# A change to a kernel

A Trainium2 kernel in raw Bass. Each change is traced through the code before it is run; then its result is given, and at the end why.

## The inputs

From the reference program:

~~~python
D_MODEL = 1024
BATCH = 1
SEQ = 256
DEPTH = 2
N_EVEN = (DEPTH + 1) // 2
N_ODD = DEPTH // 2
N_Q_HEADS = 8
N_KV_HEADS = 2
HEAD_DIM = 64
Q_GROUP = N_Q_HEADS // N_KV_HEADS
WINDOW = 128
ATTN_BLOCK = 128
ALIBI_MAX = 8.0
CONV_WIDTH_B = D_MODEL // 2
CONV_GROUPS_B = 8
CONV_K_B = 3
Q_DIM = N_Q_HEADS * HEAD_DIM
KV_DIM = N_KV_HEADS * HEAD_DIM
EVEN_IN = Q_DIM + 2 * KV_DIM + 3 * CONV_WIDTH_B
EVEN_MIX = Q_DIM + CONV_WIDTH_B
EVEN_SPLITS = (Q_DIM, Q_DIM + KV_DIM, Q_DIM + 2 * KV_DIM, Q_DIM + 2 * KV_DIM + CONV_WIDTH_B, Q_DIM + 2 * KV_DIM + 2 * CONV_WIDTH_B)
LRU_WIDTH = D_MODEL
LRU_HEADS = 8
LRU_HEAD_DIM = LRU_WIDTH // LRU_HEADS
CONV_K_C = 4
LRU_C = 8.0
D_FF = (D_MODEL * 7) // 2
N_EXPERTS = 8
TOP_K = 2
MOE_BLOCK = 128
NORM_EPS = 1e-6
NEG_INF = -1e30
ROPE_THETA = 10000.0
Q_BLOCK = 128
BIG = 1e9
NSA_HEADS = 8
NSA_KV_GROUPS = 2
NSA_HEADS_PER_GROUP = NSA_HEADS // NSA_KV_GROUPS
CMP_BLOCK = 32
CMP_STRIDE = 16
CMP_HIDDEN = 256
SLC_BLOCK = 64
SLC_TOPK = 16
def setup_inputs(seed=0):
    out = dict(first_inputs(seed))
    for name, value in second_inputs(seed + 1).items():
        if name != "x":
            out[name + "_2"] = value
    return out
def setup_inputs(seed=0):
    import zlib
    import numpy as np
    out = dict(_drawn_inputs(seed))
    spreads = {}
    factors = {'hy_q_gain': 6.118,
     'hy_k_gain': 2.854,
     'rg_gate_a_b': 50.456,
     'rg_gate_x_b': 28.748,
     'cmp_pos_k_2': 32.298,
     'cmp_pos_v_2': 3.238,
     'diff_lk1_2': 5.555,
     'diff_lk2_2': 8.0,
     'sgu_norm_2': 7.964,
     'b_merge_2': 8.0,
     'hy_sinks': 8.0,
     'diff_subln_2': 2.954}
    for name, (base, spread) in spreads.items():
        noise = np.random.default_rng([zlib.crc32(name.encode()), seed]).standard_normal(out[name].shape)
        drawn = base * np.exp(spread * noise) if base else spread * noise
        out[name] = __import__('jax').numpy.asarray(drawn.astype(out[name].dtype))
    for name, factor in factors.items():
        out[name] = (out[name] * factor).astype(out[name].dtype)
    return out
~~~

## The kernel

This version passes the check below. Parts that the changes do not touch are left out, as marked.

~~~python
import math
from contextlib import ExitStack
import concourse.bass as bass
import numpy as np
from concourse import mybir
SEQ, D, KT = 256, 1024, 8
F_DENSE, F_SECOND, F_EXPERT, EXPERTS = 3584, 2816, 3584, 8
COLS = [("norm", 64), ("qk_gain", 2), ("hy_conv", 12), ("rg_conv", 32), ("rg_cb", 8), ("rg_ab", 8),
        ("rg_xb", 8), ("rg_lam", 8), ("router", 64), ("pos_kv", 64), ("cmp_w2", 512), ("b_merge", 48),
        ("sgu_b", 8), ("subln", 2)]
CONSTS = [("ident", 128), ("triu", 128), ("iota", 128), ("block", 8), ("cmp01", 32), ("cmpadd", 32),
          ("freq", 32)]
# ... lines 13 to 27 left out
    at, out = 0, {}
# ... lines 29 to 49 left out
    def at(self, name, *key):
        if not self.walked and (name, key) not in self.value:
            return self.sem(name), 1
        other, n = self.value[name, key]
        return self.sem(other), n
# ... lines 55 to 63 left out
    def wait_ge(self, sem, value):
        if self.passed.get(sem.num, 0) < value:
            self.passed[sem.num] = value
            if self.real is not None:
                self.real.wait_ge(sem, value)
    def matmul(self, *a, **k):
        return self.real.matmul(*a, **k) if self.real else WALK
# ... lines 71 to 90 left out
    def memset(self, *a):
        return self.real.memset(*a) if self.real else WALK
# ... lines 93 to 116 left out
def two_block_kernel(nc, A, out):
# ... lines 118 to 122 left out
    COL, ncols = places(COLS)
    CON, ncons = places(CONSTS)
    ctx = ExitStack()
    with ctx:
        sg = Signals(lambda name: ctx.enter_context(nc.semaphore(name)))
        mark, at, now, also = sg.mark, sg.at, sg.now, sg.also
        class Area:
            def __init__(self, at, tag):
                self.at, self.tag = at, tag
            def __call__(self, name, shape, dtype=F32):
# ... lines 133 to 135 left out
                t = nc.alloc_sbuf_tensor_at(f"{self.tag}_{name}", shape, dtype, offset=self.at)
# ... lines 137 to 147 left out
        cst = low("cst", [128, ncons])
        col = low("col", [128, ncols])
# ... lines 150 to 155 left out
        ones = low("ones", [128, 128])
# ... lines 157 to 172 left out
        def c(name):
            a, b = CON[name]
            return cst[:, a:b]
        def k(name, lo=0, n=None):
            a, b = COL[name]
            return col[:, a + lo:(b if n is None else a + lo + n)]
        bank = [ctx.enter_context(nc.psum_tensor(f"ps{i}", [128, 512], F32)) for i in range(8)]
        ACC, AB, TR = bank[0:4], bank[4:6], bank[6:8]
        ident = c("ident")
# ... lines 182 to 221 left out
        w = A["hy_w_in"][0]
# ... lines 223 to 227 left out
        for i in (2, 3, 0, 1):
            add(f"hy.o.{i}", rows_of(A["hy_w_out"][0], 256 * i, 256 * i + 256, 0, D))
        swiglu_units("f0", F_DENSE, A["ffn_w_gate"][0], A["ffn_w_up"][0], A["ffn_w_down"][0])()
        w = A["rg_w_in"][0]
        pair("rg.x0", w, 1024, 512)
        turned_pair("rg.x1", w, 1536)
        add("rg.y0.0", rows_of(w, 0, D, 0, 256))
        add("rg.g", A["rg_gates"].rearrange("h i j -> i h j"), False)
        add("rg.y0.1", rows_of(w, 0, D, 256, 512))
        turned_pair("rg.y1", w, 512)
        for i in range(4):
            add(f"rg.o.{i}", rows_of(A["rg_w_out"][0], 256 * i, 256 * i + 256, 0, D))
        last_down = None
        for e in range(EXPERTS):
            last_down = swiglu_units(f"e{e}", F_EXPERT, A["moe_w_gate"][0, e], A["moe_w_up"][0, e],
                                     A["moe_w_down"][0, e], last_down)
        last_down()
        for l in range(2):
            w = A["w_in_2"][l]
# ... lines 247 to 249 left out
            for i in range(2):
                for n in ("k", "v"):
                    add(f"s{l}.c{n}.{i}", rows_of(A[f"cmp_{n}_w1_2"][l], 1024 * i, 1024 * i + 1024, 0, 256), False)
            for n, f0 in (("qb", 1304), ("kb", 1816), ("vb", 2328), ("u", 2840), ("v", 3352)):
                pair(f"s{l}.{n}", w, f0, 512)
            for i in range(6):
                turned_pair(f"s{l}.m{i}", A["w_merge_2"][l], 512 * i)
            for n in "acb":
                for i in range(2):
                    add(f"s{l}.b{n}.{i}", rows_of(A[f"w_branch_{n}_2"][l], 0, 512, 512 * i, 512 * i + 512))
            for i in range(4):
                add(f"s{l}.o.{i}", rows_of(A["w_out_2"][l], 256 * i, 256 * i + 256, 0, D))
            swiglu_units(f"s{l}.f", F_SECOND, A["w_ffn1_2"][l], A["w_ffn3_2"][l], A["w_ffn2_2"][l])()
# ... lines 263 to 279 left out
        def sync_weights(e, first, last):
            for u in units[first:last]:
                if u.before is None:
                    for s in u.slot.opened:
                        e.wait_ge(*at(*s))
                elif u.before.split:
                    e.wait_ge(*at("lo", u.before.name, 1))
                else:
                    e.wait_ge(*at("used", u.before.name))
                e.dma_start(u.raw, u.src).then_inc(sg.sem(f"raw{u.slot.i}"), 16)
        def load(e, name, dst, src):
            e.dma_start(dst, src).then_inc(*mark(f"d_{name}", "in", by=16))
# ... lines 292 to 312 left out
        def hi_after(e, name):
            hi_to(e, next_of(name))
        def lo_after(e, name, half=1):
            lo_to(e, next_of(name), half)
# ... lines 317 to 327 left out
        def turn4(e, key, srcs, *freed):
            p = turn_bank(e, key, *freed)
            for i, s in enumerate(srcs):
                t = e.transpose(p[:, i * 128:i * 128 + 128], s, ident[0:s.shape[0], 0:s.shape[0]])
# ... lines 332 to 358 left out
            def go(self, e, tb, a=0, b=KT):
                for q in range(a, b):
                    if q == 0:
                        open_bank(e, 4 + tb, *[(*f, tb) for f in self.freed])
                    u, j = self.tiles[q]
                    s = slice(128 * tb, 128 * tb + 128)
                    e.wait_ge(*at("hTl", self.i, tb, q))
                    natural(e, [(AB[tb][:, 0:self.n], 0, self.n)], hTh[:, q, s], hTl[:, q, s], u, j, q == 0, q == 7,
                            tb == 1 and j == u.shape[1] - 1, (*self.key, tb) if q == 7 else None)
# ... lines 368 to 371 left out
            def go(self, e, f, a=0, b=None):
                y = f // 2
                two = len(self.units) == 2
                u = self.units[y if two else 0]
                o = AB[y][:, 256 * (f % 2):256 * (f % 2) + 256]
                end = f % 2 if two else f == 3
                for q in range(a, self.width if b is None else b):
                    if q == 0 and f % 2 == 0:
                        open_bank(e, 4 + y, *[(*g, y) for g in self.freed])
                    stop = q == self.width - 1
                    turned(e, o, self.hi[:, q, :], self.lo[:, q, :], u, q, 128 * (f % 2 if two else f), q == 0, stop,
                           stop and end, (*self.key, y) if stop and f % 2 else None)
        def down(e, names, stat, start, stop, first=None, rows_first=False):
            todo = tiles(names)
            steps = [(q, tb) for q in range(len(todo)) for tb in range(2)]
            for q, tb in sorted(steps, key=lambda s: s[1]) if rows_first else steps:
                u, j = todo[q]
                if start and q == 0:
                    for n in range(2):
                        open_bank(e, 2 * tb + n, (*first, tb, n))
                yield q, tb
                natural(e, [(ACC[2 * tb + n][:, :], 512 * n, 512 * n + 512) for n in range(2)], *stat(q, tb), u, j,
                        start and q == 0, False, tb == 1 and j == u.shape[1] - 1)
        def down_last(e, names, stat, i):
            todo = tiles(names)
            h = len(todo) // 2
            for tb in range(2):
                for r in range(2):
                    for n in range(2):
                        for q in range(r * h, r * h + h):
                            u, j = todo[q]
                            yield tb, r, n, q
                            natural(e, [(ACC[2 * tb + n][:, :], 512 * n, 512 * n + 512)], *stat(q, tb), u, j, False,
# ... lines 405 to 411 stand in the diff
                  ("hTl", i, tb, 4 * n + 3))
        def act_x(e, i, tb, n):
            e.wait_ge(*at("turned", "x", i, tb, n))
            for z in range(4):
                q = 4 * n + z
                t = e.activation(hTh[:, q, 128 * tb:128 * tb + 128], turns["x", i, tb, n][:, z * 128:z * 128 + 128],
                                 AF.Identity, scale=k("norm", 8 * i + q, 1))
            t.then_inc(*mark("hTh", i, tb, n))
        def act_sq(e, i, tb, n):
            e.wait_ge(*x_ready(i, tb, n))
            e.wait_ge(*now("sq"))
            e.activation(junk[:, :], x[:, tb, n * 512:n * 512 + 512], AF.Square,
                         accum_out=ss[:, tb, n:n + 1]).then_inc(*mark("sq", i, tb, n))
        def dve_x(e, i, tb, n):
            e.wait_ge(*at("hTh", i, tb, n))
            for z in range(4):
                q = 4 * n + z
                s = slice(128 * tb, 128 * tb + 128)
                e.scalar_tensor_tensor(hTl[:, q, s], turns["x", i, tb, n][:, z * 128:z * 128 + 128],
                                       k("norm", 8 * i + q, 1), hTh[:, q, s].bitcast(F32), MUL,
                                       SUB).then_inc(*mark("hTl", i, tb, q))
        def dve_residual(e, i, tb, n):
            s = x[:, tb, n * 512:n * 512 + 512]
            e.wait_ge(*at("sum", "down", i, tb, n))
            e.tensor_tensor(s, s, ACC[2 * tb + n][:, :], ADD).then_inc(*mark("x", i, tb, n))
# ... lines 437 to 450 left out
        def r(i, tb, which=0):
# ... lines 452 to 493 left out
        def dve_diag(e, i, tb):
# ... lines 495 to 497 left out
            e.tensor_scalar(dg[:, :], ident, r(i, tb), None, MUL).then_inc(*mark("diag", i, tb))
        def pe_row(e, i, tb):
            e.wait_ge(*at("diag", i, tb))
            p = turn_bank(e, ("row", i, tb), ("row", i, tb))
            e.matmul(p[:, 0:128], ones[:, :], dg[:, :], start=True, stop=True).then_inc(*mark("turned", "row", i, tb))
# ... lines 503 to 507 left out
        def act_keep(e, dst, key, i, tb, name, *nkey, which=0, func=AF.Identity, cols=slice(0, 512)):
            e.wait_ge(*at("sum", *key, tb))
            e.wait_ge(*at("norm", i, tb))
            e.activation(dst, AB[tb][:, cols], func, scale=r(i, tb, which)).then_inc(*mark(name, *nkey, tb))
# ... lines 512 to 540 left out
        def pe_hy_scores(e, z):
# ... lines 542 to 544 left out
            e.wait_ge(*at("slope", "all"))
            e.wait_ge(*at("hy_qT", tb))
            e.wait_ge(*at("hy_kT", tb))
            for y, h in enumerate(heads):
                o = ACC[z % 3][:, y * n:y * n + n]
# ... lines 550 to 554 left out
        def dve_hy_top(e, z):
# ... lines 556 to 558 left out
            e.tensor_reduce(ns, ACC[z % 3][:, :].rearrange("p (h s) -> p h s", s=128 * (tb + 1)), AX.X, MAX,
# ... lines 560 to 562 left out
        def act_hy_p(e, z):
# ... lines 564 to 568 left out
            for y, h in enumerate(heads):
                t = e.activation(pp[z % 3][:, y * n:y * n + n], ACC[z % 3][:, y * n:y * n + n], AF.Exp,
# ... lines 571 to 580 left out
        def pe_hy_av(e, z):
# ... lines 582 to 586 left out
            for y, h in enumerate(heads):
                for s in range(tb + 1):
                    i = y * (tb + 1) + s
                    t = e.matmul(ACC[3][:, 64 * h:64 * h + 64], pT[z % 3][:, i * 128:i * 128 + 128],
# ... lines 591 to 597 left out
            e.activation(es[:, tb, :], es[:, tb, :], AF.Exp).then_inc(*mark("hy_es", tb))
        def dve_hy_o(e, tb):
            e.wait_ge(*at("hy_es", tb))
            e.tensor_tensor(den[:, tb, :], den[:, tb, :], es[:, tb, :], ADD).then_inc(*mark("step"))
            e.wait_ge(*now("step"))
            e.reciprocal(den[:, tb, :], den[:, tb, :]).then_inc(*mark("step"))
            e.wait_ge(*now("step"))
            e.wait_ge(*at("hy_av", 5 if tb else 1))
            e.tensor_tensor(by_head(on[:, tb, :]), by_head(ACC[3][:, :]),
                            den[:, tb, :].unsqueeze(2).to_broadcast([128, 8, 64]), MUL).then_inc(*mark("hy_o", tb))
        def pe_hy_oT(e, tb):
            e.wait_ge(*at("hy_o", tb))
            turn4(e, ("hy_o", tb), [on[:, tb, i * 128:i * 128 + 128] for i in range(4)], ("hy_mTl", "o", tb))
        def act_hy_oT(e, tb):
            e.wait_ge(*at("turned", "hy_o", tb))
            e.copy(mTh[:, 0:4, tb * 128:tb * 128 + 128], blocks4(turns["hy_o", tb][:, :])).then_inc(
                *mark("hy_mTh", "o", tb))
        def dve_hy_oT(e, tb):
            e.wait_ge(*at("hy_mTh", "o", tb))
# ... lines 617 to 626 stand in the diff
            pe_x(e, 0, 1, 1)
            q.go(e, 0, 4)
            q.go(e, 1)
            kv = Project(("hy_kv",), ["hy.kv.0"], 0, 256, ("hy_v",))
            kv.go(e, 0)
            pe_row(e, 0, 0)
            kv.go(e, 1)
            f = Features(("hy_c",), ["hy.c.0", "hy.c.1"], hTh, hTl, KT, ("hy_c",))
            f.go(e, 0)
            pe_row(e, 0, 1)
            f.go(e, 1)
            f.go(e, 2)
            for tb in range(2):
                e.wait_ge(*at("hy_qn", tb))
                turn4(e, ("hy_q", tb), [qn[:, tb, i * 128:i * 128 + 128] for i in range(4)], ("hy_qT", tb))
                e.wait_ge(*at("hy_kd", tb))
                turn4(e, ("hy_k", tb), [kd[:, tb, g, :, :].rearrange("p a d -> p (a d)") for g in range(2)],
                      ("hy_kT", tb))
                f.go(e, 3, 4 * tb, 4 * tb + 4)
# ... lines 646 to 670 left out
            pe_hy_pT(e, 5)
            f.go(e, 3)
            pe_hy_av(e, 4)
            def mixed(q, tb):
                s = slice(tb * 128, tb * 128 + 128)
                return mTh[:, q, s], mTl[:, q, s]
            for q, tb in down(e, ["hy.o.2", "hy.o.3"], lambda q, tb: mixed(q + 4, tb), True, False, ("x", 1),
                              True):
                e.wait_ge(*at("hy_mTl", "c", q // 2))
                if (q, tb) == (1, 0):
                    pe_hy_av(e, 5)
            pe_hy_oT(e, 1)
            for tb, n_half, n, q in down_last(e, ["hy.o.0", "hy.o.1"], mixed, 1):
                e.wait_ge(*at("hy_mTl", "o", tb))
                if (tb, n_half, n, q) == (1, 0, 0, 0):
                    pe_x(e, 1, 0, 0)
                if (tb, n_half, n, q) == (1, 0, 1, 0):
                    pe_x(e, 1, 0, 1)
# ... lines 689 to 695 stand in the diff
            hi_to(e, named["hy.q.1"])
            hi_to(e, named["hy.q.2"])
            act_x(e, 0, 1, 0)
            act_x(e, 0, 1, 1)
            act_sq(e, 0, 0, 0)
            act_sq(e, 0, 0, 1)
            hi_after(e, "hy.q.0")
            act_sq(e, 0, 1, 0)
            act_sq(e, 0, 1, 1)
            for tb in range(2):
                act_keep(e, sq[:, tb, 0:512], ("hy_q",), 0, tb, "hy_qq", func=AF.Square)
                act_keep(e, qn[:, tb, :], ("hy_q",), 0, tb, "hy_q")
                hi_after(e, f"hy.q.{tb + 1}")
            for tb in range(2):
                act_keep(e, sq[:, tb, 512:640], ("hy_kv",), 0, tb, "hy_kk", func=AF.Square, cols=slice(0, 128))
                act_keep(e, kn[:, tb, :, :].rearrange("p g d -> p (g d)"), ("hy_kv",), 0, tb, "hy_k", cols=slice(0, 128))
                act_keep(e, vn[:, tb, :, :].rearrange("p g d -> p (g d)"), ("hy_kv",), 0, tb, "hy_v",
                         cols=slice(128, 256))
# ... lines 714 to 719 stand in the diff
                             scale=gq[:, 0:1]).then_inc(*mark("hy_qT", tb))
            hi_after(e, "hy.c.1")
            act_hy_p(e, 0)
            act_hy_p(e, 1)
            act_hy_p(e, 2)
            act_hy_sink(e, 0)
            hi_after(e, "hy.u.0")
            act_hy_p(e, 3)
            act_hy_p(e, 4)
            hi_after(e, "hy.u.1")
            act_hy_p(e, 5)
            act_hy_sink(e, 1)
            act_hy_oT(e, 0)
            for y in range(2):
                e.wait_ge(*at("hy_bc", y))
                e.copy(mTh[:, 4 + 2 * y:6 + 2 * y, :], cT[:, 2 * y:2 * y + 2, :]).then_inc(*mark("hy_mTh", "c", y))
                hi_after(e, f"hy.b.{y}")
            e.wait_ge(*at("angle", 0))
# ... lines 738 to 741 left out
            e.activation(rope_cs[:, :, 0, 32:64], n_[:, :, :], AF.Sin, bias=num[:, 2:3],
                         scale=-1.0).then_inc(*mark("rope", "all"))
# ... lines 744 to 765 left out
        def dve_hy_c(e, y):
            if y == 0:
                e.wait_ge(*at("row", 0, 1))
                e.tensor_tensor(rb2[:, :], rb[:, :], rb[:, :], MUL).then_inc(*mark("rb2", "all"))
            e.wait_ge(*at("rb2", "all"))
# ... lines 771 to 779 left out
            e.wait_ge(*at("hy_cu", y))
            for f in (2 * y, 2 * y + 1):
                e.tensor_scalar(cv[:, f, :], cu[:, f, 0:SEQ], k("hy_conv", 3 * f, 1), None, MUL).then_inc(*mark("step"))
            for z in (1, 2):
                for f in (2 * y, 2 * y + 1):
                    e.wait_ge(sg.sem("step"), sg.count["step"] - 1)
                    e.scalar_tensor_tensor(cv[:, f, :], cu[:, f, z:z + SEQ], k("hy_conv", 3 * f + z, 1), cv[:, f, :], MUL,
                                           ADD).then_inc(*mark("step"))
            s = cv[:, 2 * y:2 * y + 2, :]
            e.wait_ge(*now("step"))
            e.tensor_tensor(s, s, rows2(2), MUL).then_inc(*mark("hy_cv", y))
        def dve_hy_b(e, y):
            s = cT[:, 2 * y:2 * y + 2, :]
            e.wait_ge(*at("hy_cv", y))
            e.wait_ge(*at("sum", "hy_b", y))
            e.tensor_tensor(s, cv[:, 2 * y:2 * y + 2, :], feature_bank(AB[y]), MUL).then_inc(*mark("hy_bc", y))
        def dve_hy_mix(e, y):
            e.wait_ge(*at("hy_bc", y))
            e.wait_ge(*at("hy_mTh", "c", y))
# ... lines 799 to 811 stand in the diff
            dve_x(e, 0, 0, 1)
            lo_to(e, named["hy.q.1"])
            lo_to(e, named["hy.q.2"])
            dve_x(e, 0, 1, 0)
            dve_x(e, 0, 1, 1)
            dve_norm(e, 0, 0)
            lo_after(e, "hy.q.0")
# ... lines 819 to 825 stand in the diff
            dve_row(e, 0, 0)
            dve_diag(e, 0, 1)
            dve_hy_sums(e, "hy_qq", 1, 0, 512)
            lo_after(e, "hy.q.2")
            for tb in range(2):
                dve_hy_sums(e, "hy_kk", tb, 512, 640)
            dve_hy_heads(e)
            dve_row(e, 0, 1)
# ... lines 834 to 839 stand in the diff
            for h in range(8):
                e.tensor_scalar(slope[:, h, :], ident, -(2.0 ** -(h + 1)), None, MUL)
            e.tensor_copy(identb[:, :], ident).then_inc(*mark("slope", "all"))
            for tb in range(2):
                e.wait_ge(*at("turned", "hy_k", tb))
                e.tensor_copy(kTt[:, :, tb * 128:tb * 128 + 128],
                              turns["hy_k", tb][:, 0:256].rearrange("p (g t) -> p g t", g=2)).then_inc(*mark("hy_kT", tb))
            dve_hy_c(e, 1)
            lo_after(e, "hy.c.0")
            e.wait_ge(*at("hy_const", "all"))
            dve_hy_top(e, 0)
            lo_after(e, "hy.c.1")
            dve_hy_top(e, 1)
            dve_hy_top(e, 2)
            dve_hy_sink(e, 0)
            dve_hy_pT(e, 0)
            dve_hy_u(e, 0)
            dve_hy_top(e, 3)
            dve_hy_conv(e, 0)
# ... lines 859 to 900 left out
        class Swiglu:
# ... lines 902 to 945 left out
            def act(self, e):
                end = len(self.chunks) - 1
                for f, (f0, w) in enumerate(self.chunks):
# ... lines 949 to 951 left out
                    for tb in range(2):
                        if f:
                            e.wait_ge(*at("prod", self.tag, f - 1, tb))
                        act_keep(e, f_g[:, tb, 0:w], ("gate", self.tag, f), self.i, tb, "silu", self.tag, f, func=AF.Silu,
                                 cols=slice(0, w))
# ... lines 957 to 965 left out
                    if self.i == 1 and f == 2:
                        e.wait_ge(*at("softplus", 0))
                        e.activation(le, le, AF.Exp, scale=-1.0).then_inc(*mark("rg_le", "all"))
# ... lines 969 to 1043 left out
            if h == 7:
                also("used", ("rg.g",), "gate_sum")
        def pe_rg(e):
            f = Project(("rg_x0",), ["rg.x0.0", "rg.x0.1"], 2, 512, ("rg_x0",))
            pe_begin(e, f, 2)
            f.go(e, 1, 0, 6)
            pe_rg_xT(e, 0)
            f.go(e, 1, 6)
            pe_row(e, 2, 0)
            f = Features(("rg_x1",), ["rg.x1.0", "rg.x1.1"], hTh, hTl, KT, ("rg_x1T",))
            f.go(e, 0, 0, 4)
            pe_rg_xT(e, 1)
            pe_row(e, 2, 1)
            f.go(e, 0, 4)
            f.go(e, 1)
            f.go(e, 2)
            pe_rg_gate(e, 0)
            f.go(e, 3, 0, 4)
            pe_rg_gate(e, 1)
# ... lines 1063 to 1070 stand in the diff
                f.go(e, z)
            def mixed(q, tb):
                return yh[:, q, tb * 128:tb * 128 + 128], yl[:, q, tb * 128:tb * 128 + 128]
            for q, tb in down(e, ["rg.o.0", "rg.o.1"], mixed, True, False, ("x", 3)):
                e.wait_ge(*at("rg_yl", q // 2))
            for tb, n_half, n, q in down_last(e, ["rg.o.2", "rg.o.3"], lambda q, tb: mixed(q + 4, tb), 3):
                e.wait_ge(*at("rg_yl", 2 + q // 2))
                if (tb, n_half, n, q) == (1, 0, 0, 0):
                    pe_router_x(e, 0, 0)
                if (tb, n_half, n, q) == (1, 0, 1, 0):
                    pe_router_x(e, 0, 1)
                    pe_router(e, 0, 0)
                if (tb, n_half, n, q) == (1, 1, 0, 2):
                    pe_router(e, 0, 1)
        def act_rg_gate(e, h):
            b = turns["rg_gate", h]
            e.wait_ge(*at("gate_sum", h))
            e.activation(ra[:, h, :], b[:, 0:256], AF.Sigmoid, bias=k("rg_ab", h, 1)).then_inc(*mark("rg_ra", h))
            e.activation(gi[:, h, :], b[:, 256:512], AF.Sigmoid, bias=k("rg_xb", h, 1)).then_inc(*mark("rg_gi", h))
            e.wait_ge(*at("rg_ra", h))
            e.wait_ge(*at("softplus", "all"))
            e.activation(qs[:, h, :], ra[:, h, :], AF.Tanh, scale=sp4[:, h:h + 1]).then_inc(*mark("rg_qs", h))
        def act_rg_gelu(e, i):
            y = yb[:, 2 * i:2 * i + 2, :]
            e.wait_ge(*at("rg_ya" if i < 2 else "rg_yb", i % 2))
            e.activation(y, y, AF.Gelu_apprx_tanh).then_inc(*mark("rg_gelu", i))
        def act_rg_yh(e, i):
            e.wait_ge(*at("rg_m", i))
            e.copy(yh[:, 2 * i:2 * i + 2, :], yb[:, 2 * i:2 * i + 2, :]).then_inc(*mark("rg_yh", i))
        def act_rg(e):
            for tb in range(2):
                act_keep(e, x0_rows(tb), ("rg_x0",), 2, tb, "rg_x0")
                if tb == 0:
                    hi_after(e, "rg.x0.0")
                e.wait_ge(*at("turned", "rg_x0", tb))
                e.copy(xT[:, 0:4, 3 + 128 * tb:131 + 128 * tb],
                       turns["rg_x0", tb][:, :].rearrange("p (f t) -> p f t", f=4)).then_inc(*mark("rg_x0T", tb))
            hi_after(e, "rg.x0.1")
            hi_after(e, "rg.x1.0")
            act_rg_gate(e, 0)
            act_rg_gate(e, 1)
# ... lines 1112 to 1121 stand in the diff
                e.activation(q, q, AF.Sqrt, bias=num[:, 5:6]).then_inc(*mark("rg_root", g))
            act_rg_gelu(e, 0)
            act_rg_gelu(e, 1)
            hi_after(e, "rg.y0.1")
            act_rg_yh(e, 0)
# ... lines 1127 to 1135 stand in the diff
        def dve_softplus_in(e):
            e.tensor_scalar(lz, k("rg_lam"), -1.0, None, MUL).then_inc(*mark("step"))
            e.wait_ge(*now("step"))
            e.tensor_tensor(le, lz, k("rg_lam"), MAX).then_inc(*mark("softplus", 0))
        def dve_softplus_series(e):
            e.wait_ge(*at("rg_le", "all"))
            e.tensor_scalar(ls, le, 2.0, None, ADD).then_inc(*mark("step"))
            e.wait_ge(*now("step"))
            e.reciprocal(ls, ls).then_inc(*mark("step"))
            e.wait_ge(*now("step"))
            e.tensor_tensor(ls, ls, le, MUL).then_inc(*mark("step"))
            e.wait_ge(*now("step"))
            e.tensor_tensor(ls2, ls, ls, MUL).then_inc(*mark("step"))
            e.wait_ge(*now("step"))
            e.tensor_scalar(lp, ls2, 1 / 17, 1 / 15, MUL, ADD).then_inc(*mark("step"))
            dve_softplus_terms(e, (13, 11, 9))
        def dve_softplus_terms(e, odd):
            for q in odd:
                e.wait_ge(*now("step"))
# ... lines 1155 to 1157 left out
        def dve_softplus(e):
# ... lines 1159 to 1165 left out
            e.tensor_scalar(sp8, sp4, -2.0, None, MUL).then_inc(*mark("softplus", "all"))
        def dve_rg_conv(e, f0):
# ... lines 1168 to 1171 left out
            e.wait_ge(*at("rg_pad", "all"))
# ... lines 1173 to 1212 left out
        def dve_rg_m(e, i):
            s = slice(2 * i, 2 * i + 2)
            e.wait_ge(*at("scan", i // 2))
            e.wait_ge(*at("rg_gelu", i))
            e.tensor_tensor(yb[:, s, :], yb[:, s, :], qs[:, s, :], MUL).then_inc(*mark("rg_m", i))
        def dve_rg_yl(e, i):
            s = slice(2 * i, 2 * i + 2)
            e.wait_ge(*at("rg_yh", i))
            e.tensor_tensor(yl[:, s, :], yb[:, s, :], yh[:, s, :].bitcast(F32), SUB).then_inc(*mark("rg_yl", i))
        def dve_rg(e):
            e.memset(xT[:, :, 0:3], 0.0).then_inc(*mark("rg_pad", "all"))
            dve_diag(e, 2, 0)
            lo_after(e, "rg.x0.0")
            dve_row(e, 2, 0)
            dve_diag(e, 2, 1)
            dve_rg_conv(e, 0)
            dve_row(e, 2, 1)
            dve_rg_conv(e, 2)
            lo_after(e, "rg.x0.1")
            dve_rg_x1(e, 0)
            dve_rg_conv(e, 4)
            dve_rg_x1(e, 1)
            dve_rg_conv(e, 6)
            lo_after(e, "rg.x1.0")
            dve_rg_y(e, 0)
            dve_rg_gated(e, 0)
            lo_after(e, "rg.x1.1")
            dve_rg_gated(e, 1)
            dve_rg_y(e, 1)
# ... lines 1242 to 1258 stand in the diff
            lo_after(e, "rg.o.0")
            lo_after(e, "rg.o.1")
        m = Area(ARENA, "moe")
        hh = m("hh", [128, 2, D], R)
        hl = m("hl", [128, 2, D], R)
        S1 = m("S", [128, 2, D], R)
        xh1 = m("xh1", [128, KT, SEQ], R)
        xl1 = m("xl1", [128, KT, SEQ], R)
        hf = nc.alloc_sbuf_tensor_at("moe_hf", [128, D], F32, offset=229344 - 4096)
        grow = nc.alloc_sbuf_tensor_at("moe_grow", [128, D], F32, offset=229344 - 8192)
        ST = m("ST", [128, 2, SEQ], R)
        hT32 = nc.alloc_sbuf_tensor_at("moe_hT32", [128, KT, SEQ], F32, offset=m.at)
        eyh = m("yh", [128, D], R)
        eyl = m("yl", [128, D], R)
        rw = m("rw", [128, KT, 8])
        onesb = m("ones", [128, 128], BF)
        strict = m("strict", [128, 128], BF)
        Mb = m("Mb", [128, 2, 8], BF)
# ... lines 1277 to 1288 left out
        mL, mM, mG, mt8, mtop = (small(2, 8) for _ in range(5))
        meq, mcs, mmask = (small(2, 2, 8) for _ in range(3))
        mnth = small(2, 2)
        mdiff, mexp, msum, mrec, mg2 = (small(2) for _ in range(5))
# ... lines 1293 to 1299 left out
        def pe_router(e, tb, n):
            if (tb, n) == (0, 0):
                open_bank(e, 4, ("logits", "all"))
                e.wait_ge(*at("router", "all"))
# ... lines 1304 to 1332 left out
        def pe_route(e):
# ... lines 1334 to 1337 left out
            P = open_bank(e, 5, ("ranks", "all"))
            e.wait_ge(*at("chosen", "all"))
# ... lines 1340 to 1352 left out
        def act_route(e):
# ... lines 1354 to 1368 left out
            e.activation(mexp, mdiff, AF.Exp).then_inc(*mark("share_e", "all"))
            for q in range(4):
                act_gather(e, 0, q)
        def dve_route_constants(e):
            e.memset(onesb[:, :], 1.0)
            e.tensor_tensor(strict[:, :], c("triu"), ident, SUB)
# ... lines 1375 to 1380 left out
            t.then_inc(*mark("router", "all"))
# ... lines 1382 to 1396 left out
        def dve_hot(e, x_):
            e.wait_ge(*at("places", "all"))
# ... lines 1399 to 1402 left out
        def dve_route(e):
# ... lines 1404 to 1412 left out
            e.wait_ge(*at("router", "all"))
            e.wait_ge(*at("sum", "logits"))
            e.tensor_copy(mL, AB[0][:, 0:16].rearrange("p (t e) -> p t e", t=2)).then_inc(*mark("logits", "all"))
            e.wait_ge(*at("logits", "all"))
# ... lines 1417 to 1432 left out
            e.tensor_tensor(Mb[:, :, :], mmask[:, 0], mmask[:, 1], ADD).then_inc(*mark("chosen", "all"))
# ... lines 1434 to 1436 left out
            e.tensor_copy(posc[:, :], AB[1][:, 0:24]).then_inc(*mark("ranks", "all"))
            also("places", ("all",), "ranks")
            e.wait_ge(*now("step"))
            e.wait_ge(*at("ranks", "all"))
# ... lines 1441 to 1444 left out
            e.tensor_copy(cnt[:, :], mmax).then_inc(*mark("count", "all"))
# ... lines 1446 to 1455 left out
            e.wait_ge(*at("share_e", "all"))
# ... lines 1457 to 1479 left out
        def ov_pieces(x_):
            for f in range(7):
                for kind, w in (("g", A["moe_w_gate"]), ("u", A["moe_w_up"])):
                    for q in range(KT):
                        yield (x_, f, kind, q, 0), w[0, x_, 128 * q:128 * q + 128, 512 * f:512 * f + 512]
                for q in range(4):
                    for n in range(2):
                        yield (x_, f, "d", q, n), A["moe_w_down"][0, x_, 512 * f + 128 * q:512 * f + 128 * q + 128,
# ... lines 1488 to 1501 left out
        def pe_overflow(e):
            e.wait_ge(*at("xl", 0, 3))
            for x_ in range(EXPERTS):
                e.wait_ge(*at("ov_hot", x_))
                for tb in range(2):
                    t = e.transpose(bank[7][:, 128 * tb:128 * tb + 128], ov_S[:, tb, :], ident)
# ... lines 1508 to 1513 left out
                for f in range(7):
# ... lines 1515 to 1519 left out
                    for q in range(4):
                        t = e.transpose(bank[6][:, 128 * q:128 * q + 128], ov_h[:, 128 * q:128 * q + 128], ident)
# ... lines 1522 to 1540 left out
        def dve_overflow(e):
            e.wait_ge(*at("places", "all"))
            e.wait_ge(*at("share", 1))
            e.tensor_scalar(ov_p[:, :], posc[:, 0:16], -128.0, None, ADD).then_inc(*mark("ov_p", "all"))
            e.wait_ge(*at("ov_p", "all"))
# ... lines 1546 to 1573 left out
        def where_over(e, part):
            e.wait_ge(*at("count", "all"))
# ... lines 1576 to 1598 left out
        def pe_down(e, c_):
# ... lines 1600 to 1607 left out
            if f < 6:
                for q, (u, j) in enumerate(todo):
                    yield q
                    natural(e, [(ACC[a + n][:, :], 512 * n, 512 * n + 512) for n in range(2)], f_Th[:, q, s],
                            f_Tl[:, q, s], u, j, (f, q) == (0, 0), False, j == u.shape[1] - 1)
            else:
                for n in range(2):
                    for q, (u, j) in enumerate(todo):
                        yield q + 4 * n
                        natural(e, [(ACC[a + n][:, :], 512 * n, 512 * n + 512)], f_Th[:, q, s], f_Tl[:, q, s], u, j,
# ... lines 1618 to 1664 left out
        def act_result(e, x_, n):
# ... lines 1666 to 1668 left out
            e.copy(eyh[:, 512 * n:512 * n + 512], ACC[2 * (x_ % 2) + n][:, :]).then_inc(*mark("eyh", x_, n))
        def act_moe(e):
            act_route(e)
            where_over(e, act_overflow)
            e.wait_ge(*at("moe", "all"))
# ... lines 1674 to 1724 left out
        def dve_result(e, x_, n):
            s = slice(512 * n, 512 * n + 512)
            e.wait_ge(*at("eyh", x_, n))
            e.tensor_tensor(eyl[:, s], ACC[2 * (x_ % 2) + n][:, :], eyh[:, s].bitcast(F32),
# ... lines 1729 to 1737 left out
        def dve_moe(e):
            dve_route(e)
            where_over(e, dve_overflow)
            e.memset(msm[:, 223:224], 0.0).then_inc(*mark("moe", "all"))
# ... lines 1742 to 1786 left out
        class Second:
# ... lines 1788 to 1791 left out
            def __init__(self, l):
# ... lines 1793 to 1839 left out
                self.nm, self.den, self.rg = (small(32).rearrange("p (t h k) -> p t h k", t=2, k=2) for _ in range(3))
                self.mc, self.dc = small(16), small(16)
                self.nmb, self.denb = (small(16).rearrange("p (t h k) -> p t h k", t=2, k=2) for _ in range(2))
# ... lines 1843 to 1861 left out
            def pe_scores(self, e, z):
# ... lines 1863 to 1870 left out
                for j in range(count):
                    o = {}
                    for y in range(2):
                        h = self.NSA[2 * z + y][1][j]
                        o[y] = ACC[y][:, 2 * n * j:2 * n * j + 2 * n].rearrange("p (k s) -> p k s", k=2)
# ... lines 1876 to 1885 left out
            def pe_av(self, e, z):
# ... lines 1887 to 1893 left out
                for j, h in enumerate(heads):
                    for kk in range(2):
                        for s in range(tb + 1):
                            i = (2 * j + kk) * (tb + 1) + s
                            t = e.matmul(ACC[2 + kk][:, 64 * h:64 * h + 64], self.pT[z % 2][:, 128 * i:128 * i + 128],
                                         self.vs[:, s, kk, h // 4, :], start=s == 0, stop=s == tb)
                t.then_inc(*mark("av", self.l, z))
            def pe_diff(self, e, z):
# ... lines 1902 to 1908 left out
                for y, h in enumerate(heads):
                    for kk in range(2):
                        a = 64 * kk
                        e.matmul(ACC[bs[kk]][:, n * y:n * y + n], self.qbT[a:a + 64, h, 128 * tb:128 * tb + 128],
                                 self.kbT[a:a + 64, h, 0:n], start=True, stop=False)
                    for kk in range(2):
                        t = e.matmul(ACC[bs[kk]][:, n * y + n - 128:n * y + n], identb[:, :], causal[:, 0, :], start=False,
# ... lines 1916 to 1923 left out
            def pe_dav(self, e, z):
# ... lines 1925 to 1929 left out
                for y, h in enumerate(heads):
                    for s in range(tb + 1):
                        i = y * (tb + 1) + s
                        t = e.matmul(ACC[3][:, 128 * h:128 * h + 128], self.pT[z % 2][:, 128 * i:128 * i + 128],
# ... lines 1934 to 1953 left out
            def pe_hidT(self, e):
                p = turn_bank(e, self.k("hid"), ("hidT", self.l))
                e.wait_ge(*at("hidg", self.l))
                for i in range(2):
                    t = e.transpose(p[:, 64 * i:64 * i + 64], self.hid[:, 128 * i:128 * i + 128], ident[0:64, 0:64])
# ... lines 1959 to 2221 left out
            def act_kw(self, e, tb):
                e.wait_ge(*at("k_rot", self.l, 0, tb))
                act_keep(e, self.xs[tb][:, 0:128], self.k("kw"), self.i, tb, "kept", self.l, "kw", cols=slice(0, 128))
# ... lines 2225 to 2232 left out
            def act_p(self, e, z):
# ... lines 2234 to 2242 left out
                for j, h in enumerate(heads):
                    for kk in range(2):
                        s = slice(n * (2 * j + kk), n * (2 * j + kk) + n)
                        t = e.activation(self.pp[z % 3][:, s], ACC[z % 2][:, s], AF.Exp, bias=self.nm[:, tb, h, kk:kk + 1],
                                         accum_out=self.den[:, tb, h, kk:kk + 1])
                t.then_inc(*mark("p", self.l, z))
            def act_dp(self, e, z):
                tb, heads = self.DIFF[z]
                n = 128 * (tb + 1)
                for kk in range(2):
# ... lines 2253 to 2261 left out
                    for y, h in enumerate(heads):
                        t = e.activation(self.dp(z)[kk][:, n * y:n * y + n], ACC[self.DIFF_BANKS[z][kk]][:, n * y:n * y + n],
# ... lines 2264 to 2387 left out
            def act_ob(self, e, tb):
# ... lines 2389 to 2393 left out
                e.activation(self.t1[:, :], ACC[3][:, :], AF.Square).then_inc(*mark("obs", self.l, tb))
            def dve_rope(self, e, src, H, tb, name):
# ... lines 2396 to 2398 left out
                e.wait_ge(*at("rope", "all"))
# ... lines 2400 to 2469 left out
            def dve_top(self, e, z):
                tb, heads = self.NSA[z]
                e.wait_ge(*at("scores", self.l, z))
                e.tensor_reduce(self.nm[:, tb, heads[0]:heads[-1] + 1:2, :] if len(heads) == 2 else
                                self.nm[:, tb, heads[0]:heads[0] + 1, :],
                                ACC[z % 2][:, :].rearrange("p (h k s) -> p h k s", k=2, s=128 * (tb + 1)), AX.X, MAX,
# ... lines 2476 to 2481 left out
            def dve_o(self, e, tb):
# ... lines 2483 to 2490 left out
                for kk in range(2):
                    e.wait_ge(*now("step"))
                    e.wait_ge(*now("rot"))
                    e.tensor_tensor(by_head(t1[:, :]), by_head(ACC[2 + kk][:, :]),
# ... lines 2495 to 2561 left out
            def dve_dtop(self, e, z):
                tb, heads = self.DIFF[z]
                for kk in range(2):
                    e.wait_ge(*at("dscores", self.l, z, kk))
                    e.tensor_reduce(self.nmb[:, tb, heads[0]:heads[-1] + 1, kk],
                                    ACC[self.DIFF_BANKS[z][kk]][:, :].rearrange("p (h s) -> p h s", s=128 * (tb + 1)), AX.X,
# ... lines 2568 to 2590 left out
            def dve_ob(self, e, tb):
# ... lines 2592 to 2597 left out
                e.tensor_tensor(by_head(self.ob[:, tb, :], 128), by_head(ACC[3][:, :], 128),
# ... lines 2599 to 2777 left out
                ffn_.pe(e)
        def scalar_program(e):
            done["hi"] = 0
            act_hy(e)
            first.act(e)
            act_rg(e)
            act_moe(e)
            for attn, ffn_ in blocks:
                attn.act(e)
                ffn_.act(e)
        def vector_program(e):
            done["lo"] = 0
            dve_hy(e)
            first.dve(e)
            dve_rg(e)
            dve_moe(e)
            for attn, ffn_ in blocks:
                attn.dve(e)
# ... lines 2796 to 2807 stand in the diff
                for n in range(2):
                    s = slice(512 * n, 512 * n + 512)
                    e.wait_ge(*at("final", tb, n))
                    e.dma_start(out[0, 128 * tb:128 * tb + 128, s], x[:, tb, s]).then_inc(*mark(f"out{tb}{n}", "out", by=16))
            for tb in range(2):
                for n in range(2):
# ... lines 2814 to 2820 stand in the diff
            e.wait_ge(*at("x", 2, 1, 1))
            load(e, "grow", grow[:, :], all_rows(A["norm_ffn"][1]))
            for l in range(2):
                e.wait_ge(*at("x", 4 + 2 * l, 1, 1))
                load(e, f"lam{l}", blocks[l][0].lamr[:, :, :], all_rows(A["lams"][l]))
                load(e, f"w{l}", blocks[l][0].wnat[:, :, :], A["sgu_w_2"][l].rearrange("g t s -> t g s"))
                load(e, f"sgn{l}", blocks[l][0].sgn[:, :], all_rows(A["sgu_norm_2"][l]))
            e.wait_ge(*at("x", 7, 1, 1))
            load(e, "fin", fin[:, :], all_rows(A["final_norm_2"]))
        for program in (tensor_program, vector_program, scalar_program, sync_program, pool_program):
            program(Engine())
        sg.count, sg.walked = {}, True
        with nc.Block() as block:
            @block.tensor
            def _(e):
                tensor_program(Engine(e))
            @block.vector
            def _(e):
                vector_program(Engine(e))
            @block.scalar
            def _(e):
                scalar_program(Engine(e))
            @block.sync
            def _(e):
                sync_program(Engine(e))
            @block.gpsimd
            def _(e):
# ... lines 2848 to 2852 left out
def _constants():
# ... lines 2854 to 2857 left out
    made = {
        "ident": p == c,
# ... lines 2860 to 2868 left out
    side = lambda table: np.concatenate([made[name].astype(np.float32) for name, _ in table], axis=1)
# ... lines 2870 to 2873 left out
def _small(a):
    made = {
# ... lines 2876 to 2878 left out
        "qk_gain": np.stack([np.tile(a["hy_q_gain"][0], 2), np.tile(a["hy_k_gain"][0], 2)], axis=1),
# ... lines 2880 to 2894 left out
    return np.concatenate([made[name] for name, _ in COLS], axis=1)
def kernel(**inputs):
# ... lines 2897 to 2900 left out
    arrays["consts"], arrays["masks"] = _constants()
    arrays["cols"] = _small(a)
# ... lines 2903 to 2906 left out
    fed, A = {}, {}
    for name, value in arrays.items():
        fed[f"in_{name}"] = np.ascontiguousarray(value)
        A[name] = nc.dram_tensor(f"in_{name}", value.shape, mybir.dt.from_np(value.dtype), kind="ExternalInput").ap()
    out = nc.dram_tensor("out_y", (1, SEQ, D), mybir.dt.float32, kind="ExternalOutput").ap()
    two_block_kernel(nc, A, out)
    r = run_bass_kernel_spmd(nc, [fed], core_ids=[0])
    return np.asarray(r.results[0]["out_y"])
~~~

## The check

Each version is built for the chip and then run in the instruction-level simulator with its race detector on. The run must end, and the outputs must be finite and agree with the reference within bounds. A version can fail by a data race, a semaphore race, a deadlock, NaN or inf, wrong values, a read of memory that it has not written, or a refusal by the build. The simulator fills memory that was never written with NaN and refuses most reads of bytes that still belong to an earlier tile.

## Change 1, to the kernel above

~~~diff
--- before.py
+++ after.py
@@ -405,7 +405,7 @@
                                     q == len(todo) - 1, (tb, n) == (1, 1) and j == u.shape[1] - 1,
                                     ("down", i, tb, n) if q == len(todo) - 1 else None)
         def x_ready(i, tb, n):
-            return at(f"d_x{tb}", "in") if i == 0 else at("x", i, tb, n)
+            return at(f"d_x{tb}{n}", "in") if i == 0 else at("x", i, tb, n)
         def pe_x(e, i, tb, n):
             e.wait_ge(*x_ready(i, tb, n))
             turn4(e, ("x", i, tb, n), [x[:, tb, q * 128:q * 128 + 128] for q in range(4 * n, 4 * n + 4)],
@@ -617,10 +617,17 @@
             s = slice(tb * 128, tb * 128 + 128)
             e.tensor_tensor(mTl[:, 0:4, s], blocks4(turns["hy_o", tb][:, :]), mTh[:, 0:4, s].bitcast(F32),
                             SUB).then_inc(*mark("hy_mTl", "o", tb))
+        def pe_idle(e, n):
+            for _ in range(n):
+                e.matmul(ACC[3][:, 0:128], ones[:, :], ones[:, :], start=True, stop=True)
         def pe_hy(e):
-            e.wait_ge(*at("d_cst", "in"))
+            e.wait_ge(*at("const", "all"))
+            pe_idle(e, 8)
+            e.wait_ge(*at("d_ident", "in"))
             pe_x(e, 0, 0, 0)
+            pe_idle(e, 2)
             pe_x(e, 0, 0, 1)
+            pe_idle(e, 6)
             q = Project(("hy_q",), [f"hy.q.{i}" for i in range(3)], 0, 512, ("hy_q",))
             q.go(e, 0, 0, 4)
             pe_x(e, 0, 1, 0)
@@ -689,7 +696,7 @@
         def act_hy(e):
             e.wait_ge(*at("const", "all"))
             e.activation(nv[:, 0, 3:4], num[:, 0:1], AF.Identity)
-            e.wait_ge(*at("d_col", "in"))
+            e.wait_ge(*at("d_norms", "in"))
             act_x(e, 0, 0, 0)
             hi_to(e, named["hy.q.0"])
             act_x(e, 0, 0, 1)
@@ -714,6 +721,7 @@
             hi_after(e, "hy.kv.0")
             hi_after(e, "hy.c.0")
             e.wait_ge(*at("hy_const", "all"))
+            e.wait_ge(*at("d_col", "in"))
             for tb in range(2):
                 e.wait_ge(*at("turned", "hy_q", tb))
                 e.activation(qT[:, :, tb * 128:tb * 128 + 128], blocks4(turns["hy_q", tb][:, :]), AF.Identity,
@@ -799,13 +807,13 @@
             e.tensor_tensor(mTl[:, 4 + 2 * y:6 + 2 * y, :], cT[:, 2 * y:2 * y + 2, :],
                             mTh[:, 4 + 2 * y:6 + 2 * y, :].bitcast(F32), SUB).then_inc(*mark("hy_mTl", "c", y))
         def dve_hy(e):
+            e.memset(ones[:, :], 1.0)
             for i, v in enumerate((D * EPS, 64 * EPS, math.pi / 2, 128 * EPS, 512 * EPS, 1e-30, 0, 0, -1 / 256, -1 / 512,
                                    -1 / 2048)):
                 e.memset(num[:, i:i + 1], v)
-            e.memset(ones[:, :], 1.0)
             e.memset(cu[:, :, 0:2], 0.0).then_inc(*mark("const", "all"))
             e.wait_ge(*at("const", "all"))
-            e.wait_ge(*at("d_col", "in"))
+            e.wait_ge(*at("d_norms", "in"))
             e.scalar_tensor_tensor(gq[:, :], k("qk_gain", 0, 1), 0.125 * 2.0 ** -20, k("qk_gain", 1, 1), MUL, MUL)
             dve_x(e, 0, 0, 0)
             lo_to(e, named["hy.q.0"])
@@ -819,7 +827,7 @@
             dve_norm(e, 0, 1)
             e.wait_ge(*at("d_sinks", "in"))
             e.tensor_scalar(nsink[:, :], nsink[:, :], -1.0, None, MUL).then_inc(*mark("hy_const", "all"))
-            e.wait_ge(*at("d_cst", "in"))
+            e.wait_ge(*at("d_ident", "in"))
             dve_diag(e, 0, 0)
             dve_hy_sums(e, "hy_qq", 0, 0, 512)
             lo_after(e, "hy.q.1")
@@ -834,6 +842,8 @@
             dve_hy_c(e, 0)
             lo_after(e, "hy.kv.0")
             e.wait_ge(*at("d_masks", "in"))
+            e.wait_ge(*at("d_cst", "in"))
+            e.wait_ge(*at("d_col", "in"))
             for i in range(2):
                 e.tensor_copy(causal[:, i, :], masks[:, 0:128])
             e.tensor_copy(alibi[:, :], masks[:, 128:384])
@@ -1063,8 +1073,11 @@
             f.go(e, 3, 4)
             f = Features(("rg_y0",), ["rg.y0.0", "rg.y0.1"], hTh, hTl, KT, ("rg_ya",))
             for h in range(2, 8):
-                f.go(e, h // 2 - 1, 5 * (h % 2), 5 + 3 * (h % 2))
+                n = 2 * (h - 2)
+                f.go(e, n // 8, n % 8, n % 8 + 2)
                 pe_rg_gate(e, h)
+            f.go(e, 1, 4)
+            f.go(e, 2)
             f.go(e, 3)
             f = Features(("rg_y1",), ["rg.y1.0", "rg.y1.1"], hTh, hTl, KT, ("rg_yb",))
             for z in range(4):
@@ -1112,10 +1125,10 @@
             hi_after(e, "rg.x1.1")
             for h in range(2, 8):
                 act_rg_gate(e, h)
-            hi_after(e, "rg.y0.0")
             for h in range(8):
                 e.wait_ge(*at("rg_qs", h))
                 e.activation(ra[:, h, :], ra[:, h, :], AF.Exp, scale=sp8[:, h:h + 1]).then_inc(*mark("rg_a", h))
+            hi_after(e, "rg.y0.0")
             for g in range(2):
                 q = qs[:, 4 * g:4 * g + 4, :]
                 e.wait_ge(*at("rg_qs", 4 * g + 3))
@@ -1127,9 +1140,9 @@
             act_rg_yh(e, 1)
             hi_after(e, "rg.y1.0")
             act_rg_gelu(e, 2)
-            act_rg_gelu(e, 3)
             hi_after(e, "rg.y1.1")
             act_rg_yh(e, 2)
+            act_rg_gelu(e, 3)
             act_rg_yh(e, 3)
             hi_after(e, "rg.o.0")
             hi_after(e, "rg.o.1")
@@ -1242,17 +1255,19 @@
             lo_after(e, "rg.y0.0")
             dve_rg_scan(e, 0)
             dve_rg_m(e, 0)
+            lo_after(e, "rg.y0.1", 0)
+            dve_rg_yl(e, 0)
             dve_rg_m(e, 1)
-            dve_rg_yl(e, 0)
             lo_after(e, "rg.y0.1")
             dve_rg_yl(e, 1)
             dve_rg_y(e, 2)
+            lo_after(e, "rg.y1.0")
             dve_rg_scan(e, 1)
+            dve_rg_m(e, 2)
+            lo_after(e, "rg.y1.1", 0)
+            dve_rg_yl(e, 2)
             dve_rg_y(e, 3)
-            lo_after(e, "rg.y1.0")
-            dve_rg_m(e, 2)
             dve_rg_m(e, 3)
-            dve_rg_yl(e, 2)
             lo_after(e, "rg.y1.1")
             dve_rg_yl(e, 3)
             dve_route_constants(e)
@@ -2796,12 +2811,18 @@
                 ffn_.dve(e)
         routed = next(u.i for u in units if u.before and u.before.split and u.before.s > named["e0.u0.0"].s)
         def sync_program(e):
-            load(e, "x0", x[:, 0, :], A["x"][0, 0:128, :])
-            load(e, "cst", cst[:, :], A["consts"])
-            load(e, "col", col[:, :], A["cols"])
+            n_ident, n_norm = CON["ident"][1], COL["qk_gain"][1]
+            load(e, "x00", x[:, 0, 0:512], A["x"][0, 0:128, 0:512])
+            load(e, "x01", x[:, 0, 512:1024], A["x"][0, 0:128, 512:1024])
+            load(e, "ident", cst[:, 0:n_ident], A["consts"][:, 0:n_ident])
+            load(e, "norms", col[:, 0:n_norm], A["cols"][:, 0:n_norm])
             sync_weights(e, 0, 2)
-            load(e, "x1", x[:, 1, :], A["x"][0, 128:256, :])
-            sync_weights(e, 2, routed)
+            for n in range(2):
+                load(e, f"x1{n}", x[:, 1, 512 * n:512 * n + 512], A["x"][0, 128:256, 512 * n:512 * n + 512])
+            sync_weights(e, 2, 4)
+            load(e, "col", col[:, n_norm:ncols], A["cols"][:, n_norm:ncols])
+            load(e, "cst", cst[:, n_ident:ncons], A["consts"][:, n_ident:ncons])
+            sync_weights(e, 4, routed)
             where_over(e, sync_overflow)
             sync_weights(e, routed, len(units))
             for tb in range(2):
@@ -2814,7 +2835,8 @@
                     e.wait_ge(*at(f"out{tb}{n}", "out"))
         def pool_program(e):
             for tb in range(2):
-                e.wait_ge(*at(f"d_x{tb}", "in"))
+                for n in range(2):
+                    e.wait_ge(*at(f"d_x{tb}{n}", "in"))
             load(e, "masks", masks[:, :], A["masks"])
             load(e, "sinks", nsink[:, :], all_rows(A["hy_sinks"][0]))
             load(e, "pos", pi_[:, :], A["positions_2"])
~~~

### Trace

1. Hunks in order.
 - `x_ready`: block 0 now waits on `d_x{tb}{n}`, one semaphore per 512-column half.
 - `pe_hy`: `pe_idle` is added, 8+2+6 matmuls of `ones` by `ones` into `ACC[3][:, 0:128]`, after a `const` wait; `d_ident` replaces `d_cst`.
 - `act_hy`: `d_norms` at the top, `d_col` moved down before the `qT` activation.
 - `dve_hy`: `ones` memset goes first; `d_norms` and `d_ident` replace the early waits; `d_cst` and `d_col` wait after `d_masks`.
 - `pe_rg`: the `rg_y0` tiles are distributed differently around gates 2 to 7.
 - `act_rg`: `hi_after("rg.y0.0")` follows the Exp loop; `act_rg_gelu(3)` follows `act_rg_yh(2)`.
 - `dve_rg`: half-unit `lo_after(..., 0)` calls; `rg_m`, `rg_yl`, `rg_y` reordered.
 - `sync_program`: x in four loads, `cst` and `col` in two each, weights 0–2, 2–4, 4–routed.
 - `pool_program`: four x waits.

2. x halves. `x00` writes `x[:, 0, 0:512]`, `x01` writes 512:1024, and `x1{n}` writes `512 * n:512 * n + 512` of row block 1. `pe_x(0, tb, n)` reads tiles `4n..4n+3`, columns 512n to 512n+511. `act_sq` reads the same half. Each waits for 16 on its own semaphore, so no two in-flight DMAs share a count, as the Trainium skill requires (DMA: why 16). Closed by `at(f"d_x{tb}{n}", "in")`.

3. Could x be overwritten by `dve_residual` before a load lands? It waits for `sum down`, which the PE signals after all four `pe_x` calls, and each of those waited for its half. Closed.

4. `pe_idle`. Who writes `ones` before the PE reads it? `e.memset(ones[:, :], 1.0)` is the first Vector instruction, and `const` is incremented by the last memset, that of `cu`. Vector is a strict FIFO and the increment fires on an engine instruction, not a nop. The PE waits for `const` first. Operands are SBUF fp32 of one dtype, the output is 128 fp32 columns in one bank, and `start=True, stop=True`. Legal.

5. Does the junk in `ACC[3]` reach a result? The next writers of bank 3 are PE matmuls: `pe_hy_av` and then `down`. Matmuls complete in program order. The `ACC[3]` read in `dve_hy_o` waits on `hy_av`, which is later than every idle matmul. The printed av matmul's start flag is cut off, but each of the idle writes only sets bits in its columns; if that group lacked a start flag, the kernel that passes would already go wrong. No Scalar or Vector access touches bank 3 during the opening. Transposes go to `TR`. Closed.

6. `cst` split. `CON["ident"][1]` is 128. Ident columns 0:128 come from `d_ident`. PE transposes and `dve_diag` read only those, after `d_ident`. The remaining columns 128: are triu, iota, block, cmp and freq. Printed uses: `c("triu")` in `dve_route_constants`, far after the Vector wait on `d_cst`. The "angle" producer lies in left-out lines; its consumer is late in `act_hy`, after all of the score steps. Second DMA and ident readers touch disjoint columns.

7. `col` split. `COL["qk_gain"][1]` is 64+2=66. `act_x` and `dve_x` read `norm` 0:64, and `gq` reads columns 64 and 65; all follow `d_norms`. Is `hy_conv` at 66 read before `d_col`? `dve_hy_c(e, 0)` stands above the new wait. The printed head of `dve_hy_c` squares `rb`; the `k("hy_conv", ...)` lines sit after `e.wait_ge(*at("hy_cu", y))`. `hy_cu` needs the `hy.u` features, and the driver calls `dve_hy_u(e, 0)` and `dve_hy_conv(e, 0)` separately, after the wait. So the printed conv lines fit `dve_hy_conv`, whose `def` is left out. If they were instead in `dve_hy_c(0)`, it would wait on u sums whose production precedes `hy_kT` work, which does not fit the driver. Nearly closed; the residual doubt is the left-out lines 771 to 779.

8. Scalar reads: gate biases `rg_ab`, `rg_xb` come much later than its `d_col` wait. `scale=gq` is covered by `hy_const`, which is incremented after the `gq` write on the Vector queue. Closed.

9. Sync deadlock? Order: x00, x01, ident, norms, units 0–1, x10, x11, units 2–3, col, cst, units 4 onward. Units 2 and 3 can wait only for slot release of the first units, from PE or from the lo conversions of `hy.q.*`. Vector reaches those before its `d_masks`, `d_cst`, `d_col` waits, and Scalar before its `d_col` wait. `lo_after("hy.kv.0")` may need a unit past 3; its load is queued after col and cst, which wait for nothing. Pool waits for four x semaphores, all issued early. No cycle.

10. `pe_rg` by hand, `n = 2(h-2)`. h=2: go(0,0,2). h=3: go(0,2,4). h=4: go(0,4,6). h=5: go(0,6,8). h=6: go(1,0,2). h=7: go(1,2,4). Then go(1,4) covers 4..7, go(2) and go(3) all eight. Every (f,q) occurs once. f=0 finishes before f=1's start clears the shared bank's bits. `AB[0]` is opened at f=0,q=0 and `AB[1]` at f=2,q=0. Gates write a `TR` bank, not `AB`. Closed.

11. Does finishing `rg_y0` half 0 after gate 7 deadlock Vector? `dve_rg_y(e, 0)` waits for that sum. Gates 2–7 need conv outputs; `dve_rg_conv` 0, 2, 4, 6 all precede it. Turn banks are read by `act_rg_gate`, needing `softplus all`; `dve_rg` contains no softplus call after `dve_rg_y`, so it is done earlier. Scalar runs all six gates before `hi_after("rg.y0.0")`. Formerly `hi_after("rg.y0.0")` preceded Exp; used-`rg.y0.0` now comes after gate 7, which Scalar has served. Exp waits only on its own `rg_qs`. Closed.

12. Tail, Vector against Scalar. Three units are primed (`hy.q.0..2`), so next of `y0.1` is taken as `o.0`.
 - Vector `m(0)` needs gelu 0; Scalar gelu 0 and 1 need `rg_ya` 0 and 1, both written before.
 - Vector `lo_after(y0.1, 0)` needs the hi half from Scalar `hi_after(y0.1)`, which sits before `yh(0)` and needs only PE f=3 and a raw load; all earlier lo conversions are issued.
 - `yl(0)` needs `yh(0)`, which needs `m(0)`: done. `m(1)`, then the second lo half, then `yl(1)` on `yh(1)`: done.
 - `y(2)`, `lo_after(y1.0)` on Scalar `hi_after(y1.0)`, which follows `yh(1)`: served.
 - `m(2)` needs gelu 2, which needs `rg_yb` 0, given by `y(2)`.
 - `lo_after(y1.1, 0)` needs `hi_after(y1.1)`, which on Scalar follows gelu 2 directly. It no longer sits behind gelu 3, which would need `y(3)`; that move is what keeps this acyclic.
 - `yl(2)` on `yh(2)` on `m(2)`; `y(3)`, gelu 3, `m(3)`, `yh(3)`, `yl(3)`: acyclic.

13. Half argument: `lo_after(e, name, half=1)` passes it to `lo_to`, and sync waits on `at("lo", name, 1)`, the second half, so the first half alone frees nothing. The repeated full call finishes it. The body of `lo_to` is left out. `rg_yl` and `rg_m` increments keep order 0,1,2,3, and the lines of the PE waits `rg_yl q//2` are unchanged.

14. Early writes of `yh`/`yl` rows 4:6 before `y(3)`: rows 0:4 were already written while PE read `hTh` for `y1`. The addresses of these buffers are left out. Semaphores grow by four net (two x names, ident, norms); the total cannot be formed.

15. Weighing: no failure is found. The riskiest new access is the read of `col` past 66 and `cst` past 128; the `d_cst` and `d_col` waits before `causal` on Vector close it for the printed readers. The second risk is the Vector/Scalar cycle at `lo_after(e, "rg.y1.1", 0)`, closed by `hi_after(e, "rg.y1.1")` now directly after gelu 2. The forecast is that the check passes.

Verdict before the run: it passes the check (chance of passing: 87 in 100).

### Result

The version passed the check. It also gave the right result on a Trainium2 chip.

## Why change 1 passed

A near version deadlocked:

~~~text
DeadlockException: Deadlock detected!
simulate(): machine quiescent with 20 timeline(s) still parked — deadlock:
  core 0 I-18151: parked on SemWait { wait: SyncWait { sync_type: semaphore, id: 120, ant_name: Some("rg_moved"), wait_mode: sem_ge_imm, wait_value: Some(46), wait_reg: None }, receive_overhead_ns: 7 }
  core 0 I-23054: parked on SemWait { wait: SyncWait { sync_type: semaphore, id: 123, ant_name: Some("rg_made"), wait_mode: sem_ge_imm, wait_value: Some(51), wait_reg: None }, receive_overhead_ns: 8 }
[cut]
~~~

From that version to this one:

~~~diff
--- before.py
+++ after.py
@@ -1142,6 +1142,6 @@
             act_rg_gelu(e, 2)
             hi_after(e, "rg.y1.1")
+            act_rg_yh(e, 2)
             act_rg_gelu(e, 3)
-            act_rg_yh(e, 2)
             act_rg_yh(e, 3)
             hi_after(e, "rg.o.0")
~~~

The place most easily broken is the order of the two queues at the end of the `rg` block.

Vector now runs `dve_rg_m(e, 2)`, the half conversion, `dve_rg_yl(e, 2)`, and only then `dve_rg_y(e, 3)`. `dve_rg_yl(e, 2)` waits for `rg_yh` 2 from Scalar. `act_rg_gelu(e, 3)` waits for `rg_yb` 1, which fits `dve_rg_y(e, 3)`; that body is left out. So Scalar must issue `act_rg_yh(e, 2)` before `act_rg_gelu(e, 3)`, and this version does.

The near version put `act_rg_gelu(e, 3)` first. Scalar then waited for Vector's `dve_rg_y(e, 3)`, queued behind `dve_rg_yl(e, 2)`, while Vector waited for the `act_rg_yh(e, 2)` queued behind Scalar's wait. The waits on `rg_moved` at 46 and `rg_made` at 51 are likely these two; the message names no engine, and the mapping from marks to those semaphores is left out.

In the kernel before the change, `dve_rg_y(e, 3)` stood ahead of `dve_rg_yl(e, 2)`, so gelu 3 before yh 2 was harmless there.

The deciding rule comes from the code: each engine's program waits in its own order, and a wait must not need work queued behind a peer's wait that itself needs work queued behind this wait. The message confirms the deadlock.

The trace in hindsight. The forecast was right. Step 12 decided it by walking both queues, and its chain for `yl(2)`, `y(3)` and gelu 3 is sound.

Its reason is incomplete, since that move is needed but is not enough: of `hi_after(y1.1)` no longer behind gelu 3 it says "that move is what keeps this acyclic". The near version also had that order and deadlocked; `act_rg_yh(e, 2)` must precede gelu 3 too. Step 15 repeats this with "closed by `hi_after(e, "rg.y1.1")` now directly after gelu 2".

Two side remarks are false. Step 7 says that production of the u sums "precedes `hy_kT` work", but `pe_hy` as printed runs only the q, kv and c sums up to the `hy_k` transposes, so the u sums come after them. Step 5 says that each idle matmul "only sets bits in its columns", but with `start=True` it first clears the bits of the whole bank. Neither changes the verdict.

Steps 7, 12 and 13 leaned on left-out bodies: `dve_hy_c`, the `next_of` order, and `lo_to`. The pass settles the doubts about reads of `col` and about the waits on half units.

To carry over. When work is reordered on one engine's queue, list for each moved wait what the peer must issue first, and check that none of it stands behind a peer wait that needs a later item of this queue.
